# Paged-cache loads for the sample attention: the buffers that hold page records and the point at which the sync engine issues each load

A Trainium2 kernel in raw Bass, reviewed for correctness before it was run.

## The reference

~~~python
import math
import jax
import jax.numpy as jnp
from jax import lax
import numpy as np
D_MODEL = 1024
BATCH = 1
SEQ = 256
DEPTH = 2
DEC_BATCH = 8
DEC_SEQ = 1
PAST_LEN = 2048
PAGE_SIZE = 128
RWKV_HEADS = 8
RWKV_HEAD_DIM = 64
RWKV_WIDTH = RWKV_HEADS * RWKV_HEAD_DIM
DECAY_LORA = 64
ICLR_LORA = 64
GATE_LORA = 128
GN_EPS = 64e-5
MLA_HEADS = 8
QK_NOPE_DIM = 64
QK_ROPE_DIM = 32
V_HEAD_DIM = 64
MLA_WIDTH = MLA_HEADS * V_HEAD_DIM
Q_LORA = 256
KV_LORA = 128
ROPE_THETA = 10000.0
MLA_SCALE = (QK_NOPE_DIM + QK_ROPE_DIM) ** -0.5
Q_BLOCK = 128
RWKV_PROJ = 3 * RWKV_WIDTH + DECAY_LORA + ICLR_LORA + GATE_LORA
MLA_PROJ = Q_LORA + KV_LORA + QK_ROPE_DIM
IN_PROJ = RWKV_PROJ + MLA_PROJ
MIX_WIDTH = RWKV_WIDTH + MLA_WIDTH
N_MEM = 256
MEM_HEADS = 4
MEM_HEAD_DIM = D_MODEL // MEM_HEADS
D_FF = 2816
RMS_EPS = 1e-6
kernel_name = 'hymba_rwkv7_mla_macaron_step'
def rmsnorm(x, g):
    xf = x.astype(jnp.float32)
    y = xf * lax.rsqrt(jnp.mean(xf * xf, axis=-1, keepdims=True) + RMS_EPS)
    return (y * g.astype(jnp.float32)).astype(x.dtype)
def swiglu_ffn(h, w_gate, w_up, w_down):
    return (jax.nn.silu(h @ w_gate) * (h @ w_up)) @ w_down
def rope(x, pos):
    half = QK_ROPE_DIM // 2
    inv_freq = ROPE_THETA ** (-jnp.arange(half, dtype=jnp.float32) / half)
    ang = pos.astype(jnp.float32)[:, None] * inv_freq[None, :]
    ang = ang.reshape((ang.shape[0],) + (1,) * (x.ndim - 3) + (half,))
    cos, sin = jnp.cos(ang), jnp.sin(ang)
    xf = x.astype(jnp.float32)
    x1, x2 = xf[..., :half], xf[..., half:]
    return jnp.concatenate([x1 * cos - x2 * sin, x1 * sin + x2 * cos], axis=-1).astype(x.dtype)
def token_shift(p, prev, mu):
    p_prev = jnp.concatenate([prev[:, None, :].astype(p.dtype), p[:, :-1]], axis=1)
    return p + (p_prev - p) * mu, p[:, -1]
def rwkv7_mix(p, s0, w0, w_up, a0, a_up, g_up, k_k, k_a, r_k, gn_w, gn_b):
    B, T, _ = p.shape
    H, N, W = RWKV_HEADS, RWKV_HEAD_DIM, RWKV_WIDTH
    o1 = 3 * W
    r = p[..., :W]
    k = p[..., W:2 * W]
    v = p[..., 2 * W:o1]
    wd = p[..., o1:o1 + DECAY_LORA]
    ad = p[..., o1 + DECAY_LORA:o1 + DECAY_LORA + ICLR_LORA]
    gd = p[..., o1 + DECAY_LORA + ICLR_LORA:]
    w_log = -jax.nn.softplus(-(w0 + jnp.tanh(wd) @ w_up)) - 0.5
    decay = jnp.exp(-jnp.exp(w_log.astype(jnp.float32)))
    a = jax.nn.sigmoid(a0 + ad @ a_up)
    g = jax.nn.sigmoid(gd) @ g_up
    heads = lambda t: t.astype(jnp.float32).reshape(B, T, H, N)
    kk = heads(k * k_k)
    kk = kk / jnp.maximum(jnp.linalg.norm(kk, axis=-1, keepdims=True), 1e-12)
    k = k * (1.0 + (a - 1.0) * k_a)
    r_h, k_h, v_h, a_h, w_h = heads(r), heads(k), heads(v), heads(a), heads(decay)
    b_h = kk * a_h
    def step(S, inp):
        r_t, w_t, k_t, v_t, kk_t, b_t = inp
        S_kk = jnp.einsum('bhvk,bhk->bhv', S, kk_t)
        S = S * w_t[:, :, None, :] - S_kk[..., None] * b_t[:, :, None, :] + v_t[..., None] * k_t[:, :, None, :]
        return S, jnp.einsum('bhvk,bhk->bhv', S, r_t)
    seq_first = lambda t: jnp.swapaxes(t, 0, 1)
    xs = (seq_first(r_h), seq_first(w_h), seq_first(k_h), seq_first(v_h), seq_first(kk), seq_first(b_h))
    s_last, o = lax.scan(step, s0.astype(jnp.float32), xs)
    o = seq_first(o)
    mean = jnp.mean(o, axis=-1, keepdims=True)
    var = jnp.mean(jnp.square(o - mean), axis=-1, keepdims=True)
    o = ((o - mean) * lax.rsqrt(var + GN_EPS)).reshape(B, T, W) * gn_w + gn_b
    bonus = jnp.sum(r_h * k_h * r_k, axis=-1, keepdims=True) * v_h
    out = (o + bonus.reshape(B, T, W)) * g
    return out.astype(p.dtype), s_last.astype(s0.dtype)
def mla_project(pm, pos, q_norm, w_uq, kv_norm, w_uk):
    B, T, _ = pm.shape
    c_q = rmsnorm(pm[..., :Q_LORA], q_norm)
    c_kv = rmsnorm(pm[..., Q_LORA:Q_LORA + KV_LORA], kv_norm)
    k_rope = rope(pm[..., Q_LORA + KV_LORA:], pos)
    q = (c_q @ w_uq).reshape(B, T, MLA_HEADS, QK_NOPE_DIM + QK_ROPE_DIM)
    q_rope = rope(q[..., QK_NOPE_DIM:], pos)
    q_lat = jnp.einsum('bthd,chd->bthc', q[..., :QK_NOPE_DIM], w_uk)
    return q_lat, q_rope, c_kv, k_rope
def mla_scores(q_lat, q_rope, c_kv, k_rope):
    s = jnp.einsum('bqhc,bkc->bhqk', q_lat, c_kv) + jnp.einsum('bqhr,bkr->bhqk', q_rope, k_rope)
    return s.astype(jnp.float32) * MLA_SCALE
def mla_attend_prompt(q_lat, q_rope, c_kv, k_rope):
    B, T, H, C = q_lat.shape
    nb = T // Q_BLOCK
    blocks = lambda t: jnp.moveaxis(t.reshape((B, nb, Q_BLOCK) + t.shape[2:]), 1, 0)
    k_pos = jnp.arange(T)
    def one_block(args):
        i, ql, qr = args
        s = mla_scores(ql, qr, c_kv, k_rope)
        q_pos = i * Q_BLOCK + jnp.arange(Q_BLOCK)
        s = jnp.where(k_pos[None, :] <= q_pos[:, None], s, -jnp.inf)
        pr = jax.nn.softmax(s, axis=-1).astype(c_kv.dtype)
        return jnp.einsum('bhqk,bkc->bqhc', pr, c_kv)
    o = lax.map(one_block, (jnp.arange(nb), blocks(q_lat), blocks(q_rope)))
    return jnp.moveaxis(o, 0, 1).reshape(B, T, H, C)
def mla_attend_sample(q_lat, q_rope, c_new, kr_new, ckv_past, kr_past):
    T = q_lat.shape[1]
    P = ckv_past.shape[1]
    s_past = mla_scores(q_lat, q_rope, ckv_past, kr_past)
    causal = jnp.tril(jnp.ones((T, T), dtype=bool))
    s_new = jnp.where(causal, mla_scores(q_lat, q_rope, c_new, kr_new), -jnp.inf)
    pr = jax.nn.softmax(jnp.concatenate([s_past, s_new], axis=-1), axis=-1).astype(c_new.dtype)
    return (jnp.einsum('bhqk,bkc->bqhc', pr[..., :P], ckv_past)
            + jnp.einsum('bhqk,bkc->bqhc', pr[..., P:], c_new))
def memory_kv(mem, g, w_k, w_v):
    m = rmsnorm(mem, g)
    shp = (mem.shape[0], mem.shape[1], MEM_HEADS, MEM_HEAD_DIM)
    return (m @ w_k).reshape(shp), (m @ w_v).reshape(shp)
def memory_cross_attend(h, mem_k, mem_v, w_q, w_o):
    B, T, _ = h.shape
    q = (h @ w_q).reshape(B, T, MEM_HEADS, MEM_HEAD_DIM)
    s = jnp.einsum('bthd,bmhd->bhtm', q, mem_k).astype(jnp.float32) * (MEM_HEAD_DIM ** -0.5)
    pr = jax.nn.softmax(s, axis=-1).astype(mem_v.dtype)
    return jnp.einsum('bhtm,bmhd->bthd', pr, mem_v).reshape(B, T, D_MODEL) @ w_o
def setup_inputs(seed: int = 0) -> dict:
    key = jax.random.key(seed)
    ks = iter(jax.random.split(key, 64))
    def nrm(shape, scale=1.0):
        return jax.random.normal(next(ks), shape, jnp.float32) * scale
    def gain(shape):
        return 1.0 + nrm(shape, 0.02)
    L, D = DEPTH, D_MODEL
    n_pages = PAST_LEN // PAGE_SIZE
    n_phys = (DEC_BATCH * n_pages * 5) // 4
    page_table = jax.random.permutation(next(ks), n_phys)[:DEC_BATCH * n_pages]
    page_table = page_table.reshape(DEC_BATCH, n_pages).astype(jnp.int32)
    return {
        'x_prompt': nrm((BATCH, SEQ, D)),
        'x_sample': nrm((DEC_BATCH, DEC_SEQ, D)),
        'cache_ckv': nrm((L, n_phys, PAGE_SIZE, KV_LORA)),
        'cache_krope': nrm((L, n_phys, PAGE_SIZE, QK_ROPE_DIM)),
        'state_wkv': nrm((L, DEC_BATCH, RWKV_HEADS, RWKV_HEAD_DIM, RWKV_HEAD_DIM), 0.3),
        'state_shift': nrm((L, DEC_BATCH, RWKV_PROJ)),
        'cache_mem_k': nrm((L, DEC_BATCH, N_MEM, MEM_HEADS, MEM_HEAD_DIM)),
        'cache_mem_v': nrm((L, DEC_BATCH, N_MEM, MEM_HEADS, MEM_HEAD_DIM)),
        'page_table': page_table,
        'mem_prompt': nrm((BATCH, N_MEM, D)),
        'norm_ffn1': gain((L, D)),
        'ffn1_w_gate': nrm((L, D, D_FF), D ** -0.5),
        'ffn1_w_up': nrm((L, D, D_FF), D ** -0.5),
        'ffn1_w_down': nrm((L, D_FF, D), D_FF ** -0.5),
        'norm_mix': gain((L, D)),
        'w_in': nrm((L, D, IN_PROJ), D ** -0.5),
        'shift_mu': jax.random.uniform(next(ks), (L, RWKV_PROJ), jnp.float32, 0.1, 0.9),
        'rwkv_w0': nrm((L, RWKV_WIDTH), 0.5),
        'rwkv_w_up': nrm((L, DECAY_LORA, RWKV_WIDTH), 0.5 * DECAY_LORA ** -0.5),
        'rwkv_a0': nrm((L, RWKV_WIDTH), 0.5),
        'rwkv_a_up': nrm((L, ICLR_LORA, RWKV_WIDTH), 0.5 * ICLR_LORA ** -0.5),
        'rwkv_g_up': nrm((L, GATE_LORA, RWKV_WIDTH), 2.0 * GATE_LORA ** -0.5),
        'rwkv_k_k': 0.85 + nrm((L, RWKV_WIDTH), 0.05),
        'rwkv_k_a': 1.0 + nrm((L, RWKV_WIDTH), 0.05),
        'rwkv_r_k': nrm((L, RWKV_HEADS, RWKV_HEAD_DIM), 0.1),
        'rwkv_gn_w': gain((L, RWKV_WIDTH)),
        'rwkv_gn_b': nrm((L, RWKV_WIDTH), 0.02),
        'mla_q_norm': gain((L, Q_LORA)),
        'mla_w_uq': nrm((L, Q_LORA, MLA_HEADS * (QK_NOPE_DIM + QK_ROPE_DIM)), Q_LORA ** -0.5),
        'mla_kv_norm': gain((L, KV_LORA)),
        'mla_w_uk': nrm((L, KV_LORA, MLA_HEADS, QK_NOPE_DIM), KV_LORA ** -0.5),
        'mla_w_uv': nrm((L, KV_LORA, MLA_HEADS, V_HEAD_DIM), KV_LORA ** -0.5),
        'w_out': nrm((L, MIX_WIDTH, D), MIX_WIDTH ** -0.5),
        'norm_cross': gain((L, D)),
        'norm_mem': gain((L, D)),
        'mem_w_q': nrm((L, D, D), D ** -0.5),
        'mem_w_k': nrm((L, D, D), D ** -0.5),
        'mem_w_v': nrm((L, D, D), D ** -0.5),
        'mem_w_o': nrm((L, D, D), D ** -0.5),
        'norm_ffn2': gain((L, D)),
        'ffn2_w_gate': nrm((L, D, D_FF), D ** -0.5),
        'ffn2_w_up': nrm((L, D, D_FF), D ** -0.5),
        'ffn2_w_down': nrm((L, D_FF, D), D_FF ** -0.5),
        'norm_final': gain((D,)),
    }
def reference(x_prompt, x_sample, cache_ckv, cache_krope, state_wkv, state_shift, cache_mem_k, cache_mem_v,
              page_table, mem_prompt,
              norm_ffn1, ffn1_w_gate, ffn1_w_up, ffn1_w_down, norm_mix, w_in, shift_mu,
              rwkv_w0, rwkv_w_up, rwkv_a0, rwkv_a_up, rwkv_g_up, rwkv_k_k, rwkv_k_a, rwkv_r_k, rwkv_gn_w, rwkv_gn_b,
              mla_q_norm, mla_w_uq, mla_kv_norm, mla_w_uk, mla_w_uv, w_out,
              norm_cross, norm_mem, mem_w_q, mem_w_k, mem_w_v, mem_w_o,
              norm_ffn2, ffn2_w_gate, ffn2_w_up, ffn2_w_down, norm_final):
    def trunk(x, pos, shift0, wkv0, mem_k, mem_v, attend):
        B, T, _ = x.shape
        ckvs, krs, wkvs, shifts = [], [], [], []
        for l in range(DEPTH):
            h = rmsnorm(x, norm_ffn1[l])
            x = x + 0.5 * swiglu_ffn(h, ffn1_w_gate[l], ffn1_w_up[l], ffn1_w_down[l])
            h = rmsnorm(x, norm_mix[l])
            proj = h @ w_in[l]
            p_rwkv, shift_last = token_shift(proj[..., :RWKV_PROJ], shift0[l], shift_mu[l])
            o_rwkv, wkv_last = rwkv7_mix(p_rwkv, wkv0[l], rwkv_w0[l], rwkv_w_up[l], rwkv_a0[l], rwkv_a_up[l],
                                         rwkv_g_up[l], rwkv_k_k[l], rwkv_k_a[l], rwkv_r_k[l],
                                         rwkv_gn_w[l], rwkv_gn_b[l])
            q_lat, q_rope, c_kv, k_rope = mla_project(proj[..., RWKV_PROJ:], pos, mla_q_norm[l], mla_w_uq[l],
                                                      mla_kv_norm[l], mla_w_uk[l])
            o_lat = attend(l, q_lat, q_rope, c_kv, k_rope)
            o_mla = jnp.einsum('bthc,chd->bthd', o_lat, mla_w_uv[l]).reshape(B, T, MLA_WIDTH)
            x = x + jnp.concatenate([o_rwkv, o_mla], axis=-1) @ w_out[l]
            h = rmsnorm(x, norm_cross[l])
            x = x + memory_cross_attend(h, mem_k[l], mem_v[l], mem_w_q[l], mem_w_o[l])
            h = rmsnorm(x, norm_ffn2[l])
            x = x + 0.5 * swiglu_ffn(h, ffn2_w_gate[l], ffn2_w_up[l], ffn2_w_down[l])
            ckvs.append(c_kv)
            krs.append(k_rope)
            wkvs.append(wkv_last)
            shifts.append(shift_last)
        return rmsnorm(x, norm_final), jnp.stack(ckvs), jnp.stack(krs), jnp.stack(wkvs), jnp.stack(shifts)
    Bp, Tp, _ = x_prompt.shape
    mem_k_list, mem_v_list = [], []
    for l in range(DEPTH):
        mk, mv = memory_kv(mem_prompt, norm_mem[l], mem_w_k[l], mem_w_v[l])
        mem_k_list.append(mk)
        mem_v_list.append(mv)
    new_mem_k_prompt = jnp.stack(mem_k_list)
    new_mem_v_prompt = jnp.stack(mem_v_list)
    y_prompt, new_ckv_prompt, new_krope_prompt, new_wkv_prompt, new_shift_prompt = trunk(
        x_prompt, jnp.arange(Tp),
        jnp.zeros((DEPTH, Bp, RWKV_PROJ), x_prompt.dtype),
        jnp.zeros((DEPTH, Bp, RWKV_HEADS, RWKV_HEAD_DIM, RWKV_HEAD_DIM), state_wkv.dtype),
        new_mem_k_prompt, new_mem_v_prompt,
        lambda l, ql, qr, c, k: mla_attend_prompt(ql, qr, c, k))
    Bd, Td, _ = x_sample.shape
    past_len = page_table.shape[1] * PAGE_SIZE
    def attend_sample(l, ql, qr, c, k):
        ckv_past = cache_ckv[l, page_table].reshape(Bd, past_len, KV_LORA)
        kr_past = cache_krope[l, page_table].reshape(Bd, past_len, QK_ROPE_DIM)
        return mla_attend_sample(ql, qr, c, k, ckv_past, kr_past)
    y_sample, new_ckv_sample, new_krope_sample, new_wkv_sample, new_shift_sample = trunk(
        x_sample, past_len + jnp.arange(Td), state_shift, state_wkv, cache_mem_k, cache_mem_v, attend_sample)
    return (y_prompt, y_sample, new_ckv_prompt, new_krope_prompt, new_wkv_prompt, new_shift_prompt,
            new_mem_k_prompt, new_mem_v_prompt, new_ckv_sample, new_krope_sample, new_wkv_sample, new_shift_sample)
_drawn_inputs = setup_inputs
def setup_inputs(seed=0):
    import zlib
    import numpy as np
    out = dict(_drawn_inputs(seed))
    spreads = {}
    factors = {'cache_krope': 3.705,
     'norm_ffn1': 3.015,
     'rwkv_k_k': 3.164,
     'rwkv_gn_w': 2.78,
     'rwkv_gn_b': 2.702,
     'mla_q_norm': 8.0,
     'mla_kv_norm': 3.182,
     'norm_cross': 8.0,
     'norm_mem': 2.871,
     'norm_ffn2': 5.306,
     'norm_final': 2.772}
    for name, (base, spread) in spreads.items():
        noise = np.random.default_rng([zlib.crc32(name.encode()), seed]).standard_normal(out[name].shape)
        drawn = base * np.exp(spread * noise) if base else spread * noise
        out[name] = jnp.asarray(drawn.astype(out[name].dtype))
    for name, factor in factors.items():
        out[name] = (out[name] * factor).astype(out[name].dtype)
    return out
~~~

## The kernel before

This version passed the check below.

Parts that the change does not touch are left out, as marked.

~~~python
from contextlib import ExitStack
import numpy as np
import concourse.bass as bass
from concourse import mybir
ALU = mybir.AluOpType
ACT = mybir.ActivationFunctionType
AX = mybir.AxisListType
F32 = mybir.dt.float32
I32 = mybir.dt.int32
P = 128
DEPTH, D, SEQ, NS = 2, 1024, 256, 8
NT = SEQ + NS
KD = D // P
FF = 2816
KF = FF // P
H, HD = 8, 64
NJ = H // 2
RW = 14
NOPE, ROPE, CL = 64, 32, 128
QT = 2
PAST, PAGE = 2048, 128
JS = PAST // P
REC = 2 * CL + ROPE
SLOTS = 4
CHUNK = 64
LEVELS = 6
MH, MD, NM = 4, 256, 256
MLA_SCALE = (NOPE + ROPE) ** -0.5
MEM_SCALE = MD ** -0.5
RMS_EPS, GN_EPS = 1e-6, 64e-5
DECAY_C = float(np.exp(-0.5))
NEG = -1e30
VEC = {}
# ... lines 34 to 37 left out
NV = sum(t for _, t in VEC.values())
CON = {}
# ... lines 40 to 43 left out
NC_ = sum(t for _, t in CON.values())
SW = {}
# ... lines 46 to 48 left out
NSW = sum(t for _, t in SW.values())
C_IN, C_OUT, C_Q, C_MEMK, C_MEMV, C_O = 0, 9, 13, 17, 21, 25
C_BLOCKS = 29
C_SLOTS = 2
C_EARLY = C_OUT + 2
SP_PAGES = 16
RECORDS = 4
LAG = 0
MIXED = [12, 13, 4, 5, 6, 7, 0, 1, 2, 3, 8, 9, 10, 11]
EARLY = 3 * CHUNK
UNITS = [(0, 0, 4), (0, 4, 4)] + [(1, h, 2) for h in range(0, H, 2)]
class Signal:
    def __init__(self, name, sem, total, where, unit):
        self.name, self.sem, self.unit, self.where = name, sem, unit, where
        self.base, self.per = total
        self.count = {"before": 0, "layer": 0, "after": 0}
    def by(self, instruction, times=1):
        instruction.then_inc(self.sem, self.unit)
        self.count[self.where["phase"]] += times
    def grant(self, engine):
        engine.sem_inc(self.sem, self.unit)
        self.count["before"] += 1
    def at(self, k):
        phase = self.where["phase"]
        if phase == "before":
            return self.sem, self.unit * k
        if phase == "after":
            return self.sem, self.unit * (self.base + DEPTH * self.per + k)
        return self.sem, self.where["layer"] * (self.unit * self.per) + (k + self.base) * self.unit
class Milestone:
    def __init__(self, shared, places):
# ... lines 80 to 86 left out
MILESTONES = {
# ... lines 88 to 94 left out
MILESTONE_OF = {name: shared for shared, names in MILESTONES.items() for name in names.split()}
# ... lines 96 to 103 left out
class Region:
    def __init__(self, tensor, start, end):
        self.tensor, self.at, self.end = tensor, start, end
    def take(self, *dims, parts=P):
        n = int(np.prod(dims))
        assert self.at + n <= self.end, (self.at, n, self.end)
        ap = self.tensor[0:parts, self.at:self.at + n]
        self.at += n
# ... lines 112 to 116 left out
def build(nc, t, totals):
# ... lines 118 to 120 left out
    def signal(name):
# ... lines 122 to 125 left out
        if name not in signals:
            unit = 16 if "loaded" in name or "spread" in name or "stored" in name else 1
            signals[name] = Signal(name, ctx.enter_context(nc.semaphore(name)), totals.get(name, (0, 0)), where, unit)
        return signals[name]
    def sbuf(name, shape, dtype=F32):
        return ctx.enter_context(nc.sbuf_tensor(name, shape, dtype))
    with ctx:
        ctx.enter_context(nc.allow_non_contiguous_dma("small strided pieces"))
        bank = [ctx.enter_context(nc.psum_tensor(f"bank{i}", [P, 512], F32)) for i in range(8)]
        con = sbuf("con", [P, NC_])
# ... lines 136 to 138 left out
        xT = sbuf("xT", [P, KD, NT])
        hT = sbuf("hT", [P, KD, NT])
        sq = sbuf("sq", [P, KD, NT])
        rstd = sbuf("rstd", [P, NT])
        next_gain = sbuf("next_gain", [P, KD])
        ring_a = sbuf("ring_a", [P, 2, 2, KD, P])
        ring_b = sbuf("ring_b", [P, 2, KF, P])
        ring_c = sbuf("ring_c", [P, C_SLOTS, 2 * D])
        shift0 = sbuf("shift0", [P, RW, NS])
        small = sbuf("small", [P, NSW])
        spare = sbuf("spare", [P, 1])
        page_table = sbuf("page_table", [1, NS * JS], I32)
        ARENA = 25140
        arena = sbuf("arena", [P, ARENA])
        vec_dram = nc.dram_tensor("sample_vectors", (6, NS, H * HD), F32, kind="Internal").ap()
        out_dram = nc.dram_tensor("sample_outputs", (NS, H * HD), F32, kind="Internal").ap()
# ... lines 155 to 161 left out
        def sw(name, **dims):
            at, n = SW[name]
            ap = small[:, at:at + n]
            return ap.rearrange(f"p ({' '.join(dims)}) -> p {' '.join(dims)}", **dims) if dims else ap
        ident = c("ident")
        squares, mem_squares, mem_r = sq[:, 2, :], sq[:, 3, :], sq[:, 4, 0:NM]
        r = Region(arena, 0, ARENA)
        hidden = r.take(KF, NT)
        silu = r.take(2, NT)
        r = Region(arena, 0, ARENA)
        p = r.take(RW, NT)
        MIX = r.at
# ... lines 174 to 194 left out
        RECORDS_AT = r.at
        record = [r.take(JS, REC) for _ in range(2)]
        r = Region(arena, prob_at, prob_at + 5 * 512)
        qn = r.take(NJ, NT)
# ... lines 199 to 201 left out
        s_prob = r.take(2, 512)
        s_pt = r.take(2, JS, H)
        r = Region(arena, kr_group_at, prob_at)
        s_new = r.take(H, NS, parts=NS)
# ... lines 206 to 210 left out
        s_fresh = r.take(NS, H, parts=NS)
        s_tok = r.take(CL, parts=NS)
        s_pick = r.take(NS, H)
        r = Region(arena, RECORDS_AT, RECORDS_AT + JS * REC)
        dex = r.take(NJ, SEQ)
        dinv = r.take(NJ, SEQ)
        din = r.take(NJ, SEQ)
        Bt = r.take(NJ, SEQ)
        dcm = [r.take(NJ, P)]
        r = Region(arena, RECORDS_AT + JS * REC, RECORDS_AT + 2 * JS * REC)
        AR = r.take(NJ, 2, SEQ)
        Kt = r.take(NJ, SEQ)
        dcm += [r.take(NJ, P) for _ in range(3)]
        r = Region(arena, MIX, RECORDS_AT)
        tok = [r.take(4, 512) for _ in range(2)]
        MB = [r.take(2, NJ, 2, CHUNK) for _ in range(2)]
        MK = [r.take(2, NJ, 2, CHUNK) for _ in range(2)]
        Ml = [r.take(H, CHUNK) for _ in range(2)]
        X = [r.take(H, CHUNK) for _ in range(2)]
        XT = [r.take(H, CHUNK) for _ in range(2)]
        Y = [dinv.rearrange("p j t -> p (j t)")[:, 512 * T:512 * T + 512] for T in range(2)]
        U = [Kt.rearrange("p j t -> p (j t)")[:, 512 * T:512 * T + 512] for T in range(2)]
        G = [dex.rearrange("p j t -> p (j t)")[:, 512 * T:512 * T + 512] for T in range(2)]
        squared = p[:, 8:12, :].rearrange("p j t -> p (j t)")
        Zd = G[0]
        WT = [Ml[n // 2].rearrange("p m t -> p (m t)")[:, 256 * (n % 2):256 * (n % 2) + 256] for n in range(4)]
        Z = [None] + [a.rearrange("p m t -> p (m t)") for a in X]
        Z += [dinv.rearrange("p j t -> p (j t)")[:, 512 * T:512 * T + 512] for T in range(2)]
        r = Region(ring_b[:].rearrange("p u k n -> p (u k n)"), 0, 2 * KF * P)
        logw = r.take(NJ, NT)
        cum = r.take(NJ, SEQ)
        iclr = r.take(NJ, NT)
        kk = r.take(NJ, NT)
        w1 = r.take(NJ, NT)
        svb = r.take(6, HD)
        r = Region(ring_a[:].rearrange("p u g k n -> p (u g k n)"), 0, 4 * KD * P)
        S = r.take(32, HD)
        St = r.take(32, HD)
        r = Region(sq[:].rearrange("p k n -> p (k n)"), 0, KD * NT)
        w2 = r.take(NJ, NT)
        sv = r.take(NJ, 6, NS)
        sv_tok = Region(r.tensor, 0, 3 * NT).take(NJ * P)
        svv = r.take(32)
        skk = r.take(32)
        so = r.take(32)
        s_dot = r.take(2)
        lora = Region(r.tensor, r.at, r.end).take(NT)
        so_tok = r.take(NJ * P)
        gate, bonus = w1, small[:, 0:NJ * NT].rearrange("p (j t) -> p j t", j=NJ)
        r8 = p[0:H, 12, :]
        mixT = hT
        def pages(b, g):
            if b % RECORDS < 2:
                return record[b % RECORDS][:, 4 * g:4 * g + 4, :]
            if b % RECORDS == 2:
                home = ring_c[:].rearrange("p s n -> p (s n)") if g < 3 else hT[:].rearrange("p k n -> p (k n)")
            else:
                home = ring_a[:].rearrange("p u g k n -> p (u g k n)") if g < 3 else small[:]
            at = 4 * REC * (g if g < 3 else 0)
            return home[:, at:at + 4 * REC].rearrange("p (j f) -> p j f", j=4)
        def load_page(engine, loaded, layer, b, j, at, times=1):
            entry = b * JS + j
            page = engine.value_load(page_table[0:1, bass.ds(entry, 1)])
            loaded.by(engine.dma_start(at, t["pages"][layer, page]), times)
        r = Region(arena, 0, ARENA)
        memg = r.take(KD, NM)
        KT = r.take(KD, NM)
        V = r.take(2, D)
        q = r.take(KD, NT)
        o = r.take(KD, NT)
        m_prob = r.take(4, 512)
        m_prob_t = r.take(MH, 2, SEQ)
        mem_far = r.take(4, KD * NM)
        m_rows = r.take(NS, NM)
        m_pt = r.take(NS, 2, MH)
        m_st = r.take(8, 8)
        hx = o
        oT = mixT[:, 0:NJ, :]
        def mem_slot(b):
            home = (ring_b[:].rearrange("p u k n -> p (u k n)") if b < 2 else
                    ring_a[:].rearrange("p u g k n -> p (u g k n)"))
            return home[:, KD * NM * (b % 2):KD * NM * (b % 2 + 1)] if b < 4 else mem_far[:, b - 4, :]
        SCORE_BANKS = (4, 5, 0, 1)
        early_block = arena[:, 0:2 * D]
        def place(n):
            m = n - (n > C_EARLY)
            return m, m % C_SLOTS, m // C_SLOTS + 1
        def mm(out, lhsT, rhs, start=True, stop=True):
            return nc.tensor.matmul(out, lhsT, rhs, start=start, stop=stop)
        def tp(out, in_, n=P):
            return nc.tensor.transpose(out, in_, ident[0:n, 0:n])
        kept = {}
        def wait_apart(engine, *waits):
            for s, value in waits:
                engine.wait_ge(s, value)
            if engine.engine in kept:
                engine.reg_alu(kept[engine.engine], kept[engine.engine], 16 * 3, ALU.bitwise_and)
        def keep_register(engine):
            kept[engine.engine] = engine.alloc_register("kept")
            engine.reg_mov(kept[engine.engine], 16 * 3)
        def use_register(engine):
            engine.wait_ge(signal("inputs_loaded").sem, engine.snap(kept[engine.engine]))
        block = ctx.enter_context(nc.Block())
        @block.sync
        def _(sp):
            where["phase"] = "before"
            loaded = signal("inputs_loaded")
            loaded.by(sp.dma_start(vectors[:], t["vectors"]))
            loaded.by(sp.dma_start(xT[:], t["x"]))
            loaded.by(sp.dma_start(page_table[:], t["page_table"]))
            def ffn(f, layer):
                gu, down = t[f"ffn{f + 1}_gu"], t[f"ffn{f + 1}_down"]
                with sp.Fori(0, KF // 2) as i:
                    for u in range(2):
                        sp.wait_ge(*signal(f"gu_used{u}").at(f * (KF // 2) + i))
                        signal(f"gu_loaded{u}").by(
                            sp.dma_start(ring_a[:, u], gu[layer, 2 * i + u]), KF // 2)
                sp.wait_ge(loaded.sem, 16 * 3)
                with sp.Fori(0, KD // 2) as i:
                    for u in range(2):
                        sp.wait_ge(*signal(f"down_used{u}").at(f * (KD // 2) + i))
                        signal(f"down_loaded{u}").by(
                            sp.dma_start(ring_b[:, u], down[layer, 2 * i + u]), KD // 2)
                    if f == 0:
                        for b in range(2):
                            for n in range(4):
                                j = 4 * i + n
                                load_page(sp, signal(f"past_loaded{b}"), layer, b, j,
                                          record[b][:, bass.ds(j, 1), :].rearrange("p a f -> p (a f)"), KD // 2)
            def used(m):
                n = m + (m >= C_EARLY)
                for first, name in ((C_O, "cross_ready"), (C_MEMV, "v_ready"), (C_MEMK, "kt_ready"),
                                    (C_Q, "mq_ready"), (C_OUT, "mix_ready"), (C_IN, "proj_ready")):
                    if n >= first:
                        return signal(name).at(2 * (n - first) + 2)
            def blocks(layer):
                for n in range(C_BLOCKS):
                    if n == C_OUT:
                        for b in range(2, NS):
                            sp.wait_ge(*(signal("pv_ready").at(b - 3) if b > 3 else signal("proj_ready").at(18)))
                            sp.sem_inc(signal("record_free").sem, 1)
                            _, numbers = nc.values_load_multi_w_load_instructions(
                                page_table[0:1, b * JS:b * JS + JS], engines=(mybir.EngineType.SP,))
                            for j, page in enumerate(numbers):
                                if b == 3 and j == 12:
                                    sp.wait_ge(*signal("qlat_ready").at(H))
                                    sp.sem_inc(signal("record_free").sem, 1)
                                signal(f"past_loaded{b % RECORDS}").by(
                                    sp.dma_start(pages(b, j // 4)[:, j % 4, :], t["pages"][layer, page]))
                        sp.wait_ge(*signal("pv_ready").at(7))
                        sp.sem_inc(signal("record_free").sem, 1)
                    if n != C_EARLY:
                        m, slot, _ = place(n)
                        sp.wait_ge(*(used(m - C_SLOTS) if m >= C_SLOTS else signal("cross_ready").at(0)))
                        signal(f"block_loaded{slot}").by(
                            sp.dma_start(ring_c[:, slot], t["blocks"][layer, n]))
                    if n == C_OUT + 1:
                        sp.wait_ge(*signal("operands_ready").at(2))
                        for b in range(2):
                            signal(f"mem_k_loaded{b}").by(
                                sp.dma_start(mem_slot(b), t["mem_k"][layer, b].rearrange("p a b -> p (a b)")))
            where["phase"] = "layer"
            with sp.Fori(0, DEPTH) as layer:
                where["layer"] = layer
                ffn(0, layer)
                blocks(layer)
                ffn(1, layer)
            sp.sem_inc(signal("record_free").sem, 1)
            where["phase"] = "after"
            for name, done, a, b in (("final_ready", 3, 0, 3), ("final_share", 3, 5, 8), ("final_ready", 5, 3, 5)):
                sp.wait_ge(*signal(name).at(done))
                signal("y_stored").by(sp.dma_start(t["y"][:, a:b, :], hT[:, a:b, :]))
            sp.wait_ge(*signal("y_stored").at(3))
        @block.gpsimd
        def _(pool):
            chain = Chain(pool, signal("pool_step"))
            stored = signal("stored")
            where["phase"] = "before"
            where["phase"] = "layer"
            keep_register(pool)
            with pool.Fori(0, DEPTH) as layer:
                where["layer"] = layer
                wait_apart(pool, signal("mix_added").at(0),
                           signal("cross_added").at(0))
                wait_apart(pool, signal("gate_ready0").at(3))
                signal("small_loaded").by(pool.dma_start(small[:], t["small"][layer]))
                signal("small_loaded").by(pool.dma_start(shift0[:], t["shift0"][layer]))
                wait_apart(pool, signal("ckv_ready").at(1),
                           signal("kr_ready").at(1))
                stored.by(pool.dma_start(t["o_ckv"][layer], ckv))
                stored.by(pool.dma_start(t["o_krope"][layer], kr[0:ROPE, :]))
                wait_apart(pool, signal("shifted").at(RW))
                stored.by(pool.dma_start(t["o_shift"][layer], shift_out))
                wait_apart(pool, signal("sv_tok_ready").at(1))
                signal("sv_spread").by(
                    pool.dma_start(vec_dram.rearrange("n b f -> (n b) f"), sv_tok[0:6 * NS, :]))
                wait_apart(pool, signal("sv_spread").at(1))
                for n in range(6):
                    src = vec_dram[n].rearrange("b (h k) -> (b h) k", h=H)
                    src = src.rearrange("p (o k) -> p o k", o=1).broadcast_to([NS * H, 2, HD])
                    signal("svb_loaded").by(pool.dma_start(svb[:, n, :], src))
                signal("svb_loaded").by(
                    pool.dma_start(svv, vec_dram[5].rearrange("b (g v) -> (b g) v", v=32)))
                wait_apart(pool, signal("pv_ready").at(NS))
                signal("state_loaded").by(
                    pool.dma_start(S, t["state_wkv"][layer].rearrange("b h (a v) k -> (b h a) v k", a=2)))
# ... lines 417 to 421 left out
                def keep_level(T, n):
                    signal("level_ready").by(
                        nc.gpsimd.tensor_tensor(Ml[T], compact(T), mask(c("lvl", LEVELS)[:, n, :]), ALU.mult))
                wait_apart(pool, (signal("constants_loaded").sem, 16))
                for T in range(2):
                    wait_apart(pool, signal("mb_out").at(T + 1))
# ... lines 428 to 470 left out
            for k in range(5, KD):
                signal("final_share").by(nc.gpsimd.tensor_tensor(hT[:, k, :], hT[:, k, :], rstd[:], ALU.mult))
        @block.tensor
        def _(pe):
# ... lines 475 to 479 left out
            def ffn(f):
                def gate_of(u, at, times, first=False):
                    pe.wait_ge(*signal(f"gu_loaded{u}").at(at + 1))
                    pe.wait_ge(*signal(f"gate_scaled{u}").at(at))
                    for k in range(KD):
                        if first:
                            pe.wait_ge(*signal("h_ready").at((24 if f else 0) + k + 1 - KD))
                        last = mm(bank[u][:, 0:NT], ring_a[:, u, 0, k, :], hT[:, k, :], k == 0, k == KD - 1)
                    signal(f"gate_ready{u}").by(last, times)
                def up_of(u, at, times):
                    pe.wait_ge(*signal(f"hidden_ready{u}").at(at))
                    for k in range(KD):
                        last = mm(bank[2 + u][:, 0:NT], ring_a[:, u, 1, k, :], hT[:, k, :], k == 0, k == KD - 1)
                    signal(f"gu_used{u}").by(last, times)
                at = f * (KF // 2)
                if f:
                    pe.wait_ge(*signal("cross_added").at(5))
# ... lines 497 to 506 left out
                up_of(1, at, 1)
                with pe.Fori(1, KF // 2) as i:
                    for u in range(2):
                        gate_of(u, at + i, KF // 2 - 1)
                        up_of(u, at + i, KF // 2 - 1)
                with pe.Fori(0, KD // 2) as i:
                    for u in range(2):
                        at = f * (KD // 2) + i
                        pe.wait_ge(*signal(f"down_loaded{u}").at(at + 1))
                        pe.wait_ge(*signal(f"ffn_added{u}").at(at))
                        for k in range(KF):
                            if u == 0 and k == KF - 2:
                                wait_apart(pe, *(signal(f"hidden_ready{w}").at((f + 1) * (KF // 2)) for w in range(2)))
                            last = mm(bank[4 + u][:, 0:NT], ring_b[:, u, k, :], hidden[:, k, :], k == 0, k == KF - 1)
                        signal(f"down_used{u}").by(last, KD // 2)
            def block_of(n):
# ... lines 523 to 526 left out
                pe.wait_ge(*signal(f"block_loaded{slot}").at(k))
                return ring_c[:, slot, :]
            def project(first, tile, n, rhs, ready, width=NT, h=None):
                blk = first + tile // 2
                if tile % 2 == 0:
                    block_of(blk)
                w = ring_c[:, place(blk)[1], :].rearrange("p (u k n) -> p u k n", u=2, k=KD)
                for k in range(KD):
                    if h is not None and tile == 0:
                        pe.wait_ge(*signal("h_ready").at(h + k + 1))
                    last = mm(bank[n][:, 0:width], w[:, tile % 2, k, :], rhs[:, k, 0:width], k == 0, k == KD - 1)
# ... lines 538 to 557 left out
            def mixing():
                pe.wait_ge(signal("constants_loaded").sem, 16)
                for n in range(18):
                    if n >= 4:
                        pe.wait_ge(*signal("proj_out").at(n - 3))
                    project(C_IN, n, n % 4, hT, "proj_ready", h=0)
                    if n == 0:
                        for u in range(2):
# ... lines 566 to 602 left out
                for h in range(H):
                    o0 = NOPE * (h % 2)
                    pe.wait_ge(*signal("q_out").at(min(NJ, h // 2 + 1) if h < 4 else NJ))
                    if h >= 4:
                        pe.wait_ge(*signal("qlat_out").at(h - 3))
                    signal("qlat_ready").by(mm(bank[h % 4][:, 0:NT], uk[o0:o0 + NOPE, h // 2, :],
                                               qn[o0:o0 + NOPE, h // 2, :]))
                pe.wait_ge(*signal("qr_ready").at(2))
# ... lines 611 to 625 left out
            def attention():
# ... lines 627 to 663 left out
                def scores(b):
                    wait_apart(pe, signal(f"past_loaded{b % RECORDS}").at(JS * (b // RECORDS + 1)))
                    if b:
                        wait_apart(pe, signal("s_exp_ready").at(b))
                    for g in range(4):
                        mm(bank[0][32 * g:32 * g + H, 0:512], queries(SEQ + b, qlat),
                           pages(b, g)[:, :, 0:CL], True, False)
                    for q in range(4):
                        for g in range(4):
                            out = bank[0][32 * g:32 * g + H, 0:512].rearrange("p (j k) -> p j k", j=4)
                            last = mm(out[:, :, 32 * q:32 * q + 32], queries(b, qr_group[:, q]),
                                      pages(b, g)[:, :, 2 * CL:REC], False, q == 3)
                    signal("s_ready").by(last)
                def turn(b):
# ... lines 678 to 683 left out
                def values(b):
# ... lines 685 to 687 left out
                    for i in range(4):
                        for g in range(4):
                            last = mm(bank[4][32 * g:32 * g + H, 0:CL], s_pt[:, b % 2, 4 * i + g, :], pages(b, g)[:, i, CL:2 * CL],
                                      i == 0, i == 3)
                    signal("pv_ready").by(last)
                units = len(UNITS)
                pe.wait_ge(*signal("qs_out").at(1))
# ... lines 695 to 853 left out
            def chunks():
                def outputs(n):
# ... lines 856 to 860 left out
                    for j in range(NJ):
                        for o in range(2):
                            h = 2 * j + o
                            add(out[rows_of(o), cols_of(j)], U[T][rows_of(cc), cols_of(h)],
                                MB[T][rows_of(cc), o, j, 1, :], start=n == 0 and j == 0)
                            last = add(out[rows_of(o), cols_of(j)], tok[T][rows_of(cc), 3, cols_of(h)],
                                       MK[T][rows_of(cc), o, j, 1, :], stop=True)
# ... lines 868 to 942 left out
            def mix_out():
                def half(n, half):
                    w = block_of(C_OUT + n // 2).rearrange("p (u k n) -> p u k n", u=2, k=KD)
                    for j in range(NJ):
                        k = j if half else NJ + j
                        if half and j == 0:
                            pe.wait_ge(*signal("rwkv_mixed").at(2))
                        last = mm(bank[4 + n % 4][:, 0:NT], w[:, n % 2, k, :], mixT[:, k, :], k == NJ, k == NJ - 1)
# ... lines 951 to 962 left out
            def cross():
# ... lines 964 to 975 left out
                def sample_scores(b):
                    pe.wait_ge(*signal("mq_out").at(KD))
                    pe.wait_ge(*signal(f"mem_k_loaded{b}").at(1))
                    if b >= 4 and b % 2 == 0:
                        pe.wait_ge(*signal("ms_rows").at(b // 2 - 1))
                    kt_b = mem_slot(b).rearrange("p (k m) -> p k m", k=KD)
# ... lines 982 to 1011 left out
                def sample_values(b):
# ... lines 1013 to 1015 left out
                    pe.wait_ge(*signal("m_pt_out").at(b // 2 + 1))
                    if b >= 4 and b % 2 == 0:
                        pe.wait_ge(*signal("ms_outputs").at(b // 2 - 1))
                    v_b = mem_slot(b).rearrange("p (m n) -> p m n", m=2)
# ... lines 1020 to 1040 left out
                for n in range(8):
                    T = n % 2
# ... lines 1043 to 1092 left out
        def _(act):
# ... lines 1094 to 1103 left out
            def ffn(f):
                with act.Fori(0, KF // 2) as i:
                    for u in range(2):
                        at = f * (KF // 2) + i
                        act.wait_ge(*signal(f"gate_scaled{u}").at(at + 1))
                        signal(f"silu_ready{u}").by(
                            nc.scalar.activation(silu[:, u, :], silu[:, u, :], ACT.Silu), KF // 2)
            def mixing():
                act.wait_ge(*signal("proj_out").at(3))
# ... lines 1113 to 1140 left out
                for h in range(H):
                    act.wait_ge(*signal("qlat_ready").at(h + 1))
                    run(qlat[:, h, :], bank[h % 4][:, 0:NT], done="qlat_out")
                run(spare[:, 0:1], spare[:, 0:1], ACT.Exp)
# ... lines 1145 to 1174 left out
                for m in range(NS + LAG):
# ... lines 1176 to 1188 left out
                    if b >= 0:
                        act.wait_ge(*signal("pv_ready").at(b + 1))
                        run(s_o[:, b, :], bank[4][:, 0:CL], done="o_rows")
                    if 0 < m <= units:
# ... lines 1193 to 1204 left out
            def rwkv():
                act.wait_ge(*signal("sample_out").at(1))
                act.wait_ge(*signal("stored").at(3))
                turns = [(0, 0, 0), (0, 3, 1), (1, 0, 6), (1, 3, 7), (0, 1, 6), (0, 2, 7), (1, 1, 6), (1, 2, 7)]
                def tokens(first, n):
                    for e in range(first, first + n):
                        act.wait_ge(*signal("tok_turned").at(e + 1))
                        if e < 8:
# ... lines 1213 to 1245 left out
                run(squared[:, 0:late], bank[3][:, 0:late], ACT.Square, "gn_squared")
                for n, cols in enumerate((slice(0, EARLY), slice(EARLY, NT))):
                    act.wait_ge(*signal("gn_inverse").at(n + 1))
                    run(r8[:, cols], r8[:, cols], ACT.Sqrt, "gn_rooted")
# ... lines 1250 to 1323 left out
        def _(dve):
# ... lines 1325 to 1362 left out
            def ffn(f, gain):
                stats(4 * f + 1, rstd[:])
                wait_apart(dve, signal("h_ready").at(24 if f else 0))
                with dve.Fori(0, KF // 2) as i:
                    for u in range(2):
                        at = f * (KF // 2) + i
                        dve.wait_ge(*signal(f"gate_ready{u}").at(at + 1))
                        dve.wait_ge(*signal(f"hidden_ready{u}").at(at))
                        signal(f"gate_scaled{u}").by(
                            nc.vector.tensor_tensor(silu[:, u, :], bank[u][:, 0:NT], rstd[:], ALU.mult), KF // 2)
                        dve.wait_ge(*signal(f"silu_ready{u}").at(at + 1))
                        dve.wait_ge(*signal(f"gu_used{u}").at(at + 1))
                        signal(f"hidden_ready{u}").by(
                            nc.vector.tensor_tensor(hidden[:, 2 * i + u, :], silu[:, u, :], bank[2 + u][:, 0:NT],
                                                    ALU.mult), KF // 2)
                clear(squares)
                for n in range(KD):
# ... lines 1380 to 1382 left out
                    tt(xT[:, n, :], xT[:, n, :], sq[:, u, :], ALU.add)
                    ts(hT[:, n, :], xT[:, n, :], gain(n), ALU.mult, done="h_ready")
                    tt(sq[:, u, :], xT[:, n, :], xT[:, n, :], ALU.mult)
                    tt(squares, squares, sq[:, u, :], ALU.add, f"part_added{u}")
            def mixing():
                dve.wait_ge(signal("constants_loaded").sem, 16)
                for u in range(2):
                    clear(ptmp[:, u, 0:1])
# ... lines 1391 to 1393 left out
                def evict(n):
                    dve.wait_ge(*signal("proj_ready").at(n + 1))
                    tt((cq[:, 0, :], cq[:, 1, :], ckv, kr_raw)[n] if n < 4 else ptmp[:, n % 2, 1:NT + 1],
                       bank[n % 4][:, 0:NT], rstd[:], ALU.mult, "proj_out")
# ... lines 1398 to 1400 left out
                rooted_too = signal("root_ready").at(signal("inverse_ready").count["layer"] + 2)
                for i, n in enumerate((QT * P, CL)):
                    dve.wait_ge(*signal("mla_sum_ready").at(i + 1))
                    ts(mla_r[:, i, :], bank[4 + i][:, 0:NT], 1.0 / n, ALU.mult, RMS_EPS, ALU.add)
# ... lines 1405 to 1417 left out
                dve.wait_ge(*signal("small_loaded").at(2))
                for n, j in enumerate(MIXED):
                    src = ptmp[:, n % 2, :]
                    tt(diff[:, 0:SEQ], src[:, 0:SEQ], src[:, 1:SEQ + 1], ALU.subtract)
# ... lines 1422 to 1494 left out
                def prepare(m):
# ... lines 1496 to 1501 left out
                    if m == 5:
                        dve.wait_ge(*signal("pv_ready").at(5))
                        for T in range(2):
                            cols = slice(T * P, T * P + P)
# ... lines 1506 to 1513 left out
                for m in range(NS + LAG):
# ... lines 1515 to 1519 left out
                    if b == NS - 1:
                        dve.wait_ge(*signal("pv_ready").at(b - 1))
                        rises(0)
                    if m < units:
                        row_maxima(m)
                    if b >= 0:
                        dve.wait_ge(*signal("pt_ready").at(b + 1))
                        if b >= 2:
                            dve.wait_ge(*signal("pv_ready").at(b - 1))
                        copy(s_pt[:, b % 2, :, :].rearrange("p (i g) h -> p i g h", i=4),
                             bank[2][:, 0:512].rearrange("p (i g r h) -> p i g r h", i=4, g=4, r=4)[:, :, :, 0, :],
# ... lines 1531 to 1564 left out
                copy(olat[:, :, SEQ:NT], bank[0][:, 0:NS * H].rearrange("p (b h) -> p h b", b=NS), "sample_out")
                dve.wait_ge(*signal("pv_ready").at(NS))
                tt(flat(bonus), flat(rr), flat(kc), ALU.mult)
                for j in range(NJ):
                    ts(bonus[:, j, :], bonus[:, j, :], v("r_k", j), ALU.mult, done="rkr_ready" if j == NJ - 1 else None)
            rr, kc, vv = p[:, 0:NJ, :], p[:, NJ:2 * NJ, :], p[:, 2 * NJ:3 * NJ, :]
            def dots():
                dve.wait_ge(*signal("svb_loaded").at(7))
                for i, n in enumerate((4, 2)):
                    tt(svb[:, 5, :], svb[:, n, :], svb[:, 0, :], ALU.mult)
                    total(s_dot[:, i:i + 1], svb[:, 5, :])
# ... lines 1576 to 1708 left out
            def cross():
# ... lines 1710 to 1756 left out
                for n in range(KD):
                    dve.wait_ge(*signal("cross_ready").at(n + 1))
                    tt(xT[:, n, :], xT[:, n, :], bank[n % 4][:, 0:NT], ALU.add, "cross_added")
                    ts(hT[:, n, :], xT[:, n, :], v("ffn2", n), ALU.mult, done="h_ready")
                    add_square(xT[:, n, :], squares, n % 2)
            where["phase"] = "before"
# ... lines 1763 to 1769 left out
            for k in range(KD):
                ts(hT[:, k, :], xT[:, k, :], vectors[:, k:k + 1], ALU.mult, done="h_ready")
            dve.wait_ge(*signal("x_squared").at(1))
            tt(sq[:, 4:6, :], sq[:, 4:6, :], sq[:, 6:8, :], ALU.add)
# ... lines 1774 to 1792 left out
            for k in range(KD):
                if k < 5:
                    tt(hT[:, k, :], hT[:, k, :], rstd[:], ALU.mult, "final_ready")
    return ({name: (s.count["before"], s.count["layer"]) for name, s in signals.items()}
            | {name: m.places for name, m in milestones.items()})
# ... lines 1798 to 1835 left out
def kernel(**inputs):
# ... lines 1837 to 1839 left out
    L = DEPTH
# ... lines 1841 to 1860 left out
    uk = a["mla_w_uk"].transpose(0, 2, 3, 1).reshape(L, NJ, P, CL).transpose(0, 2, 1, 3)
    arrays["small"] = np.concatenate(
        [x.reshape(L, P, -1) for x in (uq[..., :NOPE], uq[..., NOPE:], uk, a["mla_w_uv"],
                                       np.concatenate([a["rwkv_w_up"], a["rwkv_a_up"]], 1), a["rwkv_g_up"])], 2)
# ... lines 1865 to 1873 left out
    rope = a["cache_krope"].reshape(L, -1, 4, PAGE // 4, ROPE).transpose(0, 1, 2, 4, 3).reshape(L, -1, P, PAGE // 4)
    arrays["pages"] = np.concatenate([a["cache_ckv"].transpose(0, 1, 3, 2), a["cache_ckv"], rope], 3)
    arrays["state_wkv"] = a["state_wkv"]
    arrays["mem_k"] = a["cache_mem_k"].reshape(L, NS, NM, KD, P).transpose(0, 1, 4, 3, 2)
    arrays["mem_v"] = a["cache_mem_v"].reshape(L, NS, 2, P, D).transpose(0, 1, 3, 2, 4)
    arrays["page_table"] = a["page_table"].reshape(1, NS * JS)
    arrays = {k: np.ascontiguousarray(v) for k, v in arrays.items()}
    outs = {"y": (P, KD, NT), "o_ckv": (L, P, NT), "o_krope": (L, ROPE, NT), "o_wkv": (L, P, NJ, P),
# ... lines 1882 to 1884 left out
    for _ in range(2):
        nc = bacc.Bacc("TRN2", target_bir_lowering=False, num_devices=1)
        t = {k: nc.dram_tensor(f"in_{k}", v.shape, mybir.dt.from_np(v.dtype), kind="ExternalInput").ap()
             for k, v in arrays.items()}
        t.update({k: nc.dram_tensor(f"out_{k}", s, F32, kind="ExternalOutput").ap() for k, s in outs.items()})
# ... lines 1890 to 1904 left out
~~~

## The change

The change starts fetching the third sample's latent-cache pages while the input projection is still running, instead of after all 18 projection tiles. To do so it moves records with `b % RECORDS == 2` into `ring_a`, which is idle once the first FFN's gate and up weights have been used, and moves records with `b % RECORDS == 3` into `ring_c`. Twelve of sample 2's pages are issued three at a time between projection blocks 4 to 7. The last four go into `hT` once the projection has finished with it, and the remaining samples follow as before.

~~~diff
--- before.py
+++ after.py
@@ -262,11 +262,11 @@
         def pages(b, g):
             if b % RECORDS < 2:
                 return record[b % RECORDS][:, 4 * g:4 * g + 4, :]
             if b % RECORDS == 2:
-                home = ring_c[:].rearrange("p s n -> p (s n)") if g < 3 else hT[:].rearrange("p k n -> p (k n)")
+                home = ring_a[:].rearrange("p u g k n -> p (u g k n)") if g < 3 else hT[:].rearrange("p k n -> p (k n)")
             else:
-                home = ring_a[:].rearrange("p u g k n -> p (u g k n)") if g < 3 else small[:]
+                home = ring_c[:].rearrange("p s n -> p (s n)") if g < 3 else small[:]
             at = 4 * REC * (g if g < 3 else 0)
             return home[:, at:at + 4 * REC].rearrange("p (j f) -> p j f", j=4)
         def load_page(engine, loaded, layer, b, j, at, times=1):
             entry = b * JS + j
@@ -343,21 +343,38 @@
                                     (C_Q, "mq_ready"), (C_OUT, "mix_ready"), (C_IN, "proj_ready")):
                     if n >= first:
                         return signal(name).at(2 * (n - first) + 2)
             def blocks(layer):
+                def numbers_of(b):
+                    _, numbers = nc.values_load_multi_w_load_instructions(
+                        page_table[0:1, b * JS:b * JS + JS], engines=(mybir.EngineType.SP,))
+                    return numbers
+                def load(b, numbers, first, end):
+                    for j in range(first, end):
+                        signal(f"past_loaded{b % RECORDS}").by(
+                            sp.dma_start(pages(b, j // 4)[:, j % 4, :], t["pages"][layer, numbers[j]]))
                 for n in range(C_BLOCKS):
+                    if n == 4:
+                        for u in range(2):
+                            sp.wait_ge(*signal(f"gu_used{u}").at(KF // 2))
+                        sp.sem_inc(signal("record_free").sem, 1)
+                        numbers = numbers_of(2)
+                    if 4 <= n < 8:
+                        load(2, numbers, 3 * (n - 4), 3 * (n - 4) + 3)
                     if n == C_OUT:
-                        for b in range(2, NS):
-                            sp.wait_ge(*(signal("pv_ready").at(b - 3) if b > 3 else signal("proj_ready").at(18)))
-                            sp.sem_inc(signal("record_free").sem, 1)
-                            _, numbers = nc.values_load_multi_w_load_instructions(
-                                page_table[0:1, b * JS:b * JS + JS], engines=(mybir.EngineType.SP,))
-                            for j, page in enumerate(numbers):
-                                if b == 3 and j == 12:
-                                    sp.wait_ge(*signal("qlat_ready").at(H))
-                                    sp.sem_inc(signal("record_free").sem, 1)
-                                signal(f"past_loaded{b % RECORDS}").by(
-                                    sp.dma_start(pages(b, j // 4)[:, j % 4, :], t["pages"][layer, page]))
+                        sp.wait_ge(*signal("proj_ready").at(18))
+                        sp.sem_inc(signal("record_free").sem, 1)
+                        load(2, numbers, 12, JS)
+                        for b in range(3, NS):
+                            if b > 3:
+                                sp.wait_ge(*signal("pv_ready").at(b - 3))
+                                sp.sem_inc(signal("record_free").sem, 1)
+                            numbers = numbers_of(b)
+                            load(b, numbers, 0, 12)
+                            if b == 3:
+                                sp.wait_ge(*signal("qlat_ready").at(H))
+                                sp.sem_inc(signal("record_free").sem, 1)
+                            load(b, numbers, 12, JS)
                         sp.wait_ge(*signal("pv_ready").at(7))
                         sp.sem_inc(signal("record_free").sem, 1)
                     if n != C_EARLY:
                         m, slot, _ = place(n)
~~~

## The check

The check is the build for the chip, then a run in the instruction-level simulator with its race detector on. The run must end, and the outputs must be finite and agree with the reference within bounds. The ways it can end:

A. it passes
B. a data race: two accesses to the same memory (SBUF, PSUM or DRAM) that nothing orders, a PSUM bank conflict among them
C. a semaphore race: a wait that different increments can meet, or an increment or clear that is not ordered with a wait and can change what the wait sees
D. deadlock or hang: instructions wait on each other for ever, whether the build finds the cycle, the simulator stops, or the run times out
E. NaN or inf turns up in an output or on the way
F. wrong values: finite, but they differ from the reference by more than the check allows
G. a read of memory that was never written or still holds another tile's data, or an access out of bounds
H. the build refuses the kernel: no space, an operand or instruction that the hardware rules do not allow, or a check of the builder such as low-precision accumulation
I. the chip stops the program with an error

## The review, before the run

**Sizes and layout.** Three groups of pages take 3 × 4 × 288 = 3456 floats. `ring_a` has 2·2·8·128 = 4096 and `ring_c` has 2·2048 = 4096, so both homes fit. Group 3 stays in `hT` and `small` as before.

**Early load into `ring_a` (b = 2).** The last readers are the first FFN's up matmuls. `gu_used{u}` rises once for the peeled trip and ten times in the loop, so `at(KF // 2)` = 11 covers them all. The wait cannot deadlock, because the PE reaches 11 before it projects anything. The visible uses of `ring_a` by `S`, `St`, memory slots 2 and 3 and the second FFN's gate and up weights come later. The load of `S` waits for `pv_ready.at(NS)`, which covers sample 6.

**`hT` and `small`.** `load(2, numbers, 12, JS)` follows `proj_ready.at(18)`, so `hT` is no longer read by the projection. Sample 3's last group follows `qlat_ready.at(H)`. Both match the old guards.

**`ring_c` for b = 3.** It is filled after `proj_ready.at(18)`, so blocks 7 and 8 have been consumed.

**Reuse between samples.** Sample b waits for `pv_ready.at(b - 3)`, which means `values(b - 4)` is done. Sample 6 replaces 2 in `ring_a`, and sample 7 replaces 3 in `ring_c` after `pv_ready.at(4)`. Both are sound.

**Counts.** `past_loaded2` still receives 12 + 4 = 16 completions for b = 2 and 16 for b = 6, against waits of `JS * (b // RECORDS + 1)`. `record_free` still gets eight increments per layer. Sixteen page numbers are live at a time, as before, now across the block loads. The page table was waited for in `ffn`.

**Handing `ring_c` back to the weight blocks.** This place deserves the least trust. After the last page load the code still reads `sp.wait_ge(*signal("pv_ready").at(7))`. Since `values(b)` makes the (b+1)-th increment, 7 means samples 0 to 6 are finished. Before the change that was exact: the last tenant of `ring_c` was sample 6, and sample 7 lived in `ring_a`. Now 7 % 4 = 3 selects `ring_c`, so its last tenant is sample 7, whose `values(7)` makes increment 8.

The next statement is the load of block `C_OUT` = 9. `place(9)` gives m = 9, slot 1. Its other guard, `used(7)`, is `proj_ready.at(16)`, met long ago. The DMA therefore writes `ring_c` columns 2048–4095. Sample 7's group 1 occupies 1152–2303 and group 2 occupies 2304–3455.

`values(7)` reads `pages(b, g)[:, i, CL:2 * CL]`. For g = 1, i = 3 this is columns 2144–2271, and all of g = 2 also lies in slot 1. Block 10 goes to slot 0 with the guard `proj_ready.at(18)`, also already met, and covers group 0 and most of group 1. No line orders these two block DMAs after `values(7)`.

The sync engine does not wait for `past_loaded3` either. Nothing visible on its side orders sample 7's page DMAs before the block DMAs to the same bytes. The Trainium skill's "DMA: Bandwidth & Descriptors" says two DMAs on one queue are not ordered in their writes and that only the completion semaphore orders them. Waiting for `pv_ready.at(8)` would order both, because `scores(7)` waits for those pages.

This happens in layer 0 on every run, so the race detector should see an unordered DMA write against a PE read, or DMA write against DMA write. Without the detector, sample 7's attention could use weights as values and come out wrong but finite.

Chances: A 3%, B 90%, C 2%, D 1%, E 0.5%, F 2%, G 0.5%, H 0.5%, I 0.5%.

Forecast: B

## The result

The version failed with a data race.

~~~text
RaceCondition: Single-core race (core 0)
WRITE(ring_c) without proper synchronization with prior op READ(ring_c) which is PE instruction #1069, but this WRITE is only synchronized with PE instructions through #1064. The current op is SDMA packets on HWDGE queue of SP (qSPDynamicHW) engines 0,1,2,3,4,5,6,7,8,9,10,11,12,13,14,15 (#170 on engine 0).
Prior Instruction I-2863 :  PE Matmult out=[dt.float32@bank0_set+16384:[[512, 8], [1, 512]]] in=[dt.float32@ring_c_set+1152:[[4096, 128], [288, 4], [1, 128]], dt.float32@arena_set+10567:[[25140, 128], [264, 8]]] start_tensor_calc=True stop_tensor_calc=False tile_size=(128, 32) tile_position=(0, 32) 
Current Instruction I-1295 :  SP DMACopy out=[dt.float32@ring_c_set+2048:[[4096, 128], [1, 2048]], R64[SP_bcreg0_lo:SP_bcreg0_hi]] in=[dt.float32@in_blocks_set:R[SP_tmp_1293][[2048, 128], [1, 2048]], R64[SP_bcreg0_lo:SP_bcreg0_hi]] queue=qSPDynamicHW mode=Copy oob_is_err=True cce_op=AluOpType.bypass single_packet=False ant_dge_precooked=True  update:S[block_loaded1]+=16
~~~

## The repair

A later version passed the same check. Against the failing version:

~~~diff
--- before.py
+++ after.py
@@ -368,19 +368,19 @@
                             if b > 3:
                                 sp.wait_ge(*signal("pv_ready").at(b - 3))
                                 sp.sem_inc(signal("record_free").sem, 1)
                             numbers = numbers_of(b)
                             load(b, numbers, 0, 12)
                             if b == 3:
                                 sp.wait_ge(*signal("qlat_ready").at(H))
                                 sp.sem_inc(signal("record_free").sem, 1)
                             load(b, numbers, 12, JS)
-                        sp.wait_ge(*signal("pv_ready").at(7))
+                        sp.wait_ge(*signal("pv_ready").at(NS))
                         sp.sem_inc(signal("record_free").sem, 1)
                     if n != C_EARLY:
                         m, slot, _ = place(n)
                         sp.wait_ge(*(used(m - C_SLOTS) if m >= C_SLOTS else signal("cross_ready").at(0)))
                         signal(f"block_loaded{slot}").by(
                             sp.dma_start(ring_c[:, slot], t["blocks"][layer, n]))
                     if n == C_OUT + 1:
                         sp.wait_ge(*signal("operands_ready").at(2))
                         for b in range(2):
~~~

## Why

The change swaps the homes of two record classes in `pages(b, g)`. Samples with `b % RECORDS == 2` (2 and 6) now use `ring_a`. Samples with `b % RECORDS == 3` (3 and 7) now use `ring_c`. The guard that hands `ring_c` back to the weight blocks was kept:

`sp.wait_ge(*signal("pv_ready").at(7))`

`values(b)` makes the (b+1)-th increment of `pv_ready`, so 7 means that samples 0 to 6 are done. In the version that passed, sample 6 was the last tenant of `ring_c` and sample 7 lay in `ring_a`, so 7 was exact. After the swap the last tenant is sample 7, whose end is increment 8.

The next DMA on the sync engine is block `C_OUT` = 9. `place(9)` gives slot 1, so it writes columns 2048 to 4095 of `ring_c`. Its other guard, `used(7)`, is `proj_ready.at(16)`, long since met.

The message fits this point by point:

- **The write.** It goes to `ring_c_set+2048`, is 2048 long and updates `block_loaded1`. Before block 9 of layer 0 the sync engine issues 3 inputs, 22 gate and up blocks, 8 down blocks, 32 pages for samples 0 and 1, 9 weight blocks and 96 pages, which is 170. Counted from zero, block 9 is number 170, which agrees with `#170 on engine 0`.
- **The read.** It starts at `ring_c_set+1152`, has steps of 288 by 4 and runs of 128, and its output is at `tile_position=(0, 32)`. This is the `g` = 1 matmul of `scores`, which reads `pages(b, g)[:, :, 0:CL]`. Its runs start at 1152, 1440, 1728 and 2016.
- **The overlap.** The last run covers 2016 to 2143, so columns 2048 to 2143 are shared. The `g` = 0 matmul ends at column 991, so this is the first matmul of the sample to touch slot 1.
- **The sample.** Only samples 3 and 7 use `ring_c`. Sample 3 is finished at `pv_ready` 4, so the unordered one is sample 7.

The tool says the write is ordered after PE instructions through #1064, and the read is #1069. So `scores(7)` comes after the matmul that satisfies the wait.

The repair is one line: `pv_ready.at(7)` becomes `pv_ready.at(NS)`, with `NS` = 8. Increment 8 sits on the last matmul of `values(7)`. It follows `scores(7)`, which itself waits for `past_loaded3` to count all 32 page loads. The wait therefore orders block 9, and the later blocks on the same engine, after both the reads and the page DMAs of sample 7. It cures the fault and does not merely silence the check, and the later version passed. No later block load is needed for sample 7's attention, so waiting longer closes no cycle. The `record_free` increment after it and the rest of the hunk are unchanged.

The early loads of sample 2 into `ring_a` play no part, and the passing version keeps them. The runs do not show whether the block data would have landed before `scores(7)` or `values(7)` read the records. They also do not show what outputs would have resulted without the detector.

## On a chip

Yes, it could do harm: nothing in the code orders the weight DMA after the matmuls that read sample 7's records, so those matmuls could take output weights as keys or values and give finite wrong numbers, depending on timing. This rests on the code and on the Trainium skill's "DMA: Bandwidth & Descriptors", by which DMA engines do not wait on semaphores themselves and any wait happens on the issuing sequencer before dispatch. No chip run is shown.

## The review in hindsight

The review was right in letter and in cause. The step that decided it was asking who the last tenant of `ring_c` is after the swap: "Now 7 % 4 = 3 selects `ring_c`, so its last tenant is sample 7, whose `values(7)` makes increment 8." It then followed block 9 to slot 1 and checked that its second guard was already met.

One small omission: it named the reads of `values(7)` and the page DMAs but not the reads of `scores(7)`, and gave, correctly for `values(7)`, "columns 2144–2271" for `g` = 1. The tool named an earlier read, the key half of the same page in `scores(7)`, columns 2048 to 2143. `pages(b, g)[:, :, 0:CL]` in `scores` shows that read. The conclusion does not change, since the same missing wait leaves all of them unordered.

## What to carry to other kernels

When a change swaps which users share a buffer, work out the last user of each buffer again and compare its completion count with every wait that frees the buffer, above all waits that the diff leaves untouched. A literal such as `at(7)` can encode the old assignment without naming it. Check the columns of the next write against every read of the last user, not only its final one. A wait for the last user's final read can also order the DMAs that filled the buffer, if that user itself waited for them.
